# A change to a kernel

A Trainium2 kernel in raw Bass. Each change is traced through the code before it is run; then its result is given, and at the end why.

## The inputs

From the reference program:

~~~python
D_MODEL = 1024
BATCH = 1
SEQ = 512
DEPTH = 2
HEAD_DIM = 64
ROPE_THETA = 10000.0
NORM_EPS = 1e-6
BLOCK = 128
NEG_INF = -1e30
A_Q_HEADS = 8
A_KV_HEADS = 2
A_HALF_WINDOW = 128
B_GROUPS = ((128, 1), (512, 4), (2048, 16))
B_HEADS_PER_GROUP = 4
MOE_GROUPS = 4
EXPERTS_PER_GROUP = 8
N_EXPERTS = MOE_GROUPS * EXPERTS_PER_GROUP
EXPERT_TOP_K = 2
D_EXPERT = 256
MOE_CHUNK = 1024
A_Q_DIM = A_Q_HEADS * HEAD_DIM
A_KV_DIM = A_KV_HEADS * HEAD_DIM
B_DIM = B_HEADS_PER_GROUP * HEAD_DIM
IN_SPLITS = [A_Q_DIM, A_KV_DIM, A_KV_DIM] + [B_DIM] * (3 * len(B_GROUPS)) + [D_MODEL, D_MODEL]
D_IN = sum(IN_SPLITS)
IN_OFFSETS = [int(v) for v in np.cumsum(IN_SPLITS)[:-1]]
kernel_name = 'hybrid_gqa_dilated_hmoe_encoder'
_drawn_inputs = setup_inputs
def setup_inputs(seed: int = 0) -> dict:
    key = jax.random.key(seed)
    ks = jax.random.split(key, 16)
    f32 = jnp.float32
    nrm = lambda k, shape, scale: jax.random.normal(k, shape, f32) * scale
    return {
        'x': jax.random.normal(ks[0], (BATCH, SEQ, D_MODEL), f32),
        'attn_norm_g': 1.0 + nrm(ks[1], (DEPTH, D_MODEL), 0.01),
        'w_in': nrm(ks[2], (DEPTH, D_MODEL, D_IN), D_MODEL ** -0.5),
        'a_sink': nrm(ks[3], (DEPTH, A_Q_HEADS), 0.5),
        'w_branch_a': nrm(ks[4], (DEPTH, A_Q_DIM, D_MODEL), A_Q_DIM ** -0.5),
        'w_branch_b': nrm(ks[5], (DEPTH, B_DIM, D_MODEL), B_DIM ** -0.5),
        'w_out': nrm(ks[6], (DEPTH, D_MODEL, D_MODEL), D_MODEL ** -0.5),
        'ffn_norm_g': 1.0 + nrm(ks[7], (DEPTH, D_MODEL), 0.01),
        'w_router_group': nrm(ks[8], (DEPTH, D_MODEL, MOE_GROUPS), D_MODEL ** -0.5),
        'b_router_group': nrm(ks[9], (DEPTH, MOE_GROUPS), 0.01),
        'w_router_expert': nrm(ks[10], (DEPTH, D_MODEL, N_EXPERTS), D_MODEL ** -0.5),
        'b_router_expert': nrm(ks[11], (DEPTH, N_EXPERTS), 0.01),
        'w_exp_gate': nrm(ks[12], (DEPTH, N_EXPERTS, D_MODEL, D_EXPERT), D_MODEL ** -0.5),
        'w_exp_up': nrm(ks[13], (DEPTH, N_EXPERTS, D_MODEL, D_EXPERT), D_MODEL ** -0.5),
        'w_exp_down': nrm(ks[14], (DEPTH, N_EXPERTS, D_EXPERT, D_MODEL), D_EXPERT ** -0.5),
        'final_norm_g': 1.0 + nrm(ks[15], (D_MODEL,), 0.01),
    }
def setup_inputs(seed=0):
    import zlib
    import numpy as np
    out = dict(_drawn_inputs(seed))
    spreads = {}
    factors = {'attn_norm_g': 3.298,
     'a_sink': 64.0,
     'b_router_expert': 2.694,
     'final_norm_g': 32.805,
     'b_router_group': 6.032}
    for name, (base, spread) in spreads.items():
        noise = np.random.default_rng([zlib.crc32(name.encode()), seed]).standard_normal(out[name].shape)
        drawn = base * np.exp(spread * noise) if base else spread * noise
        out[name] = __import__('jax').numpy.asarray(drawn.astype(out[name].dtype))
    for name, factor in factors.items():
        out[name] = (out[name] * factor).astype(out[name].dtype)
    return out
~~~

## The kernel

This version passes the check below. Parts that the changes do not touch are left out, as marked.

~~~python
import math
from contextlib import ExitStack
import concourse.bass as bass
from concourse import mybir
FP32 = mybir.dt.float32
F32R = mybir.dt.float32r
BF16 = mybir.dt.bfloat16
I32 = mybir.dt.int32
U32 = mybir.dt.uint32
ALU = mybir.AluOpType
ACT = mybir.ActivationFunctionType
AX = mybir.AxisListType
P = 128
T = 512
TT = T // P
D = 1024
KD = D // P
DH = 64
EPS = 1e-6
SCALE = DH ** -0.5
NE = 32
NGRP = 4
EPG = NE // NGRP
# ... lines 24 to 32 stand in the diff
BLOCK_B = [(V, 0), (V, 1), (V, 2), (R, 0), (R, 1), (R, 2), (R, 3), (R, 4), (R, 5)]
BLOCKS = [BLOCK_A, BLOCK_B, BLOCK_B]
QKV = [(b, kind, idx) for b, blk in enumerate(BLOCKS) for kind, idx in blk]
NQ = len(QKV)
NGATE = 3 * KD
NOUT = 8
NT = NQ + NGATE + NOUT
# ... lines 40 to 43 left out
NSTEP_A, NSTEP_B = 16, 4
# ... lines 45 to 47 left out
    order, turned = [], [0]
# ... lines 49 to 54 left out
    order += [("turn", waiting.pop()), ("tile", nxt)]
# ... lines 56 to 60 left out
        last = nxt
# ... lines 62 to 75 left out
ORDER = attention_order()
K_ORDER = [6, 7, 0, 1, 2, 3, 4, 5]
C_COS, C_SIN, C_ID, C_TRI, C_ONE, C_IOTA = 0, 512, 1024, 1152, 1280, 1408
C_TOK = C_IOTA + CAP
C_THR = C_TOK + 8
C_END = C_THR + 8
MA, MB = 3 * P, T + 2 * P
# ... lines 83 to 88 stand in the diff
        return -(-n // 32) * 32
    KB = 1024
    base = after(nc.sbuf_base)
    R_X, R_C, R_W, R_H, R_Q, R_S = (base + n * KB for n in (0, 16, 31, 79, 135, 183))
# ... lines 93 to 101 left out
    g_col = par[:, KD * NLOG + NLOG:KD * NLOG + NLOG + KD]
# ... lines 103 to 114 stand in the diff
    o_lo = at("o_lo", R_H + 44 * KB, [6, T], F32R)
    qk_a = at("qk_a", R_Q, [5, T], FP32)
# ... lines 117 to 125 left out
    m_hi = at("m_hi", R_Q, [KD, T], F32R)
    m_lo = at("m_lo", R_Q + 16 * KB, [KD, T], F32R)
# ... lines 128 to 150 stand in the diff
        return cst[:, a:a + n]
    ident = c(C_ID, P)
    _w = [0]
    def word(n, *shape):
        a = _w[0]
        _w[0] += n
        v = rt[:, a:a + n]
        if len(shape) == 2:
            v = v.rearrange("p (a b) -> p a b", b=shape[1])
        if len(shape) == 3:
# ... lines 161 to 167 stand in the diff
    top_g = word(TT * 8, TT, 8)
    idx_g = word(TT * 8, TT, 8)
# ... lines 170 to 177 left out
    oh8 = word(TT * 2 * EPG, TT, 2, EPG)
# ... lines 179 to 191 stand in the diff
    nm2 = small[:, 32:36]
    rsum = small[:, 36:40]
# ... lines 194 to 196 left out
    with ctx:
        bank = [ctx.enter_context(nc.psum_tensor(f"bank{i}", [P, T], FP32)) for i in range(8)]
        def sem(name):
            return ctx.enter_context(nc.semaphore(name))
        def sems(*names):
            return [sem(n) for n in names]
        cst_ld, par_ld, gr_ld = sems("cst_ld", "par_ld", "gr_ld")
        x_ld = sems(*(f"x_ld{t}" for t in range(TT)))
        raw_ld = sems("raw_ld0", "raw_ld1")
        hi_ok, lo_ok, w_used = sems("hi_ok", "lo_ok", "w_used")
        x_ok, sq_ok, ms_ok, rt_ok, rs_ok, xn_ok, xt_ok = sems("x_ok", "sq_ok", "ms_ok", "rt_ok", "rs_ok", "xn_ok", "xt_ok")
        hhi_ok, hlo_ok = sems("hhi_ok", "hlo_ok")
        pj_act, pj_dve, sn_ok, rope_ok, vt_ok, v_ok = sems("pj_act", "pj_dve", "sn_ok", "rope_ok", "vt_ok", "v_ok")
        sw_ld = sems("sw_ld0", "sw_ld1")
        sc_ok, mx_ok, ex_ok, pr_ok, tr_ok = sems("sc_ok", "mx_ok", "ex_ok", "pr_ok", "tr_ok")
        pta_ok, ptd_ok, pv_ok, ohi_ok, olo_ok = sems("pta_ok", "ptd_ok", "pv_ok", "ohi_ok", "olo_ok")
# ... lines 213 to 236 stand in the diff
                (("sp", nc.sync), ("act", nc.scalar), ("pe", nc.tensor), ("dve", nc.vector), ("pool", nc.gpsimd))}
# ... lines 238 to 242 left out
        def hold(eng, s, value):
            eng.wait_ge(s, value)
            eng.sem_inc(held[eng.engine], 1)
# ... lines 246 to 254 left out
        def _(sp):
            for t in range(TT):
                sp.dma_start(x[:, t, :], x_in[t * P:(t + 1) * P, :]).then_inc(x_ld[t], 16)
            def load_tile(l, i):
                if i >= 2:
                    need(sp, hi_ok, l * NT + i - 1)
                    need(sp, lo_ok, l * NT + i - 1)
                else:
# ... lines 263 to 282 stand in the diff
                    return
                r = ROPES[i]
                hold(sp, pj_act, l * NQ + i + 1)
                if r >= 2:
                    sp.wait_ge(rope_ok, l * ROPES[NQ] + r - 1)
                for q in range(4):
                    sp.dma_start(swp[q * 32:q * 32 + 32, r % 2, :], pj[(q ^ 1) * 32:(q ^ 1) * 32 + 32, r % 2, :]).then_inc(sw_ld[r % 2], 16)
            with sp.Fori(0, L) as l:
                for i in range(NT):
                    if 4 <= i < NQ + 4:
                        swap_halves(l, i - 4)
                    load_tile(l, i)
# ... lines 295 to 312 stand in the diff
                    sp.dma_start(dn[0][:, :, :, :].rearrange("p e k n -> p e (k n)"),
# ... lines 314 to 321 stand in the diff
                        sp.dma_start(yld[:, k, t, :], y_rows[k * T + t * P:k * T + (t + 1) * P, :]).then_inc(yl_ld[k][t], 16)
            for t in range(TT):
                sp.wait_ge(fin_ok, t + 1)
                sp.dma_start(out[t * P:(t + 1) * P, :], yld[:, 1, t, :]).then_inc(out_st, 16)
            sp.wait_ge(out_st, TT * 16)
# ... lines 327 to 330 left out
        def _(pe):
# ... lines 332 to 340 left out
            def project(dst, i, k0=0, src=(h_hi, h_lo), kn=KD):
                for k in range(kn):
                    last = three(dst, wt(i, k0 + k), (src[0][:, k, :], src[1][:, k, :]), k == 0, k == kn - 1)
                return last
# ... lines 345 to 352 stand in the diff
                    pe.wait_ge(xn_ok, l * TT + t + 1)
# ... lines 354 to 528 left out
                pe.wait_ge(rk_ok, l + 1)
# ... lines 530 to 621 stand in the diff
                    down(0, ov_dn)
                    pe.wait_ge(ov_y, q + 1)
                overflow(pe, l, more_experts)
        @block.scalar
# ... lines 626 to 633 stand in the diff
                if i >= 2:
                    act.wait_ge(w_used, l * NT + it * 6 + i - 1)
                run(w_hi[i % 2][:, :], raw[:, i % 2, :], ACT.Copy).then_inc(hi_ok, 1)
            def square(t, l):
                act.wait_ge(x_ok, l * TT + t + 1)
# ... lines 639 to 654 left out
            with act.Fori(0, L) as l:
# ... lines 656 to 744 left out
                def copy_xtr(t, l=l):
                    act.wait_ge(xtr_ok, l * TT + t + 1)
                    run(xtr[:, 0:4, t * P:(t + 1) * P], bank[2 * (t % 2)][:, :].rearrange("p (k n) -> p k n", k=4),
                        ACT.Copy).then_inc(xtra_ok, 1)
# ... lines 749 to 751 left out
                for t in range(TT):
# ... lines 753 to 760 stand in the diff
                run(ge, ge, ACT.Exp).then_inc(ra_ok, 1)
# ... lines 762 to 798 stand in the diff
            square(TT - 1, L)
# ... lines 800 to 803 left out
        def _(dve):
            v = nc.vector
            tt, ts, stt = v.tensor_tensor, v.tensor_scalar, v.scalar_tensor_tensor
# ... lines 807 to 813 left out
            v.memset(rounds_i[0:1, :], 0)
# ... lines 815 to 821 stand in the diff
            def split_lo(l, i, it=0):
                need(dve, hi_ok, l * NT + it * 6 + i + 1)
                tt(w_lo[i % 2][:, :], raw[:, i % 2, :], w_hi[i % 2][:, :].bitcast(FP32), ALU.subtract).then_inc(lo_ok, 1)
            def mean(t, n):
                one = slice(t, t + 1)
                dve.wait_ge(sq_ok, n + 1)
                ts(ms[:, one], ss[:, one], 1.0 / D, EPS, ALU.mult, ALU.add).then_inc(ms_ok, 1)
            def rstd(one, n):
# ... lines 830 to 835 left out
                v.drain()
                ts(nt2[:, one], nt2[:, one], -0.5, 1.5, ALU.mult, ALU.add)
# ... lines 838 to 846 stand in the diff
                if t:
                    mean(t - 1, t - 1)
                    rstd(slice(t - 1, t), t - 1).then_inc(rs_ok, 1)
            masks_in()
            v.drain()
            with dve.Fori(0, L) as l:
# ... lines 853 to 963 left out
                for i in range(NQ + NGATE + 3, NT):
                    split_lo(l, i)
                    if i == NQ + NGATE + 5:
# ... lines 967 to 973 stand in the diff
                for t in range(TT):
# ... lines 975 to 1051 left out
                v.drain()
                ts(rankm, rankm, -NEVER, None, ALU.add)
# ... lines 1054 to 1104 stand in the diff
                v.drain()
                v.tensor_copy(rounds_i[0:1, bass.ds(2 * l, 2)], rounds_f[0:1, :])
                v.drain()
# ... lines 1108 to 1160 stand in the diff
            rstd(slice(TT - 1, TT), 2 * L * TT + TT - 1).then_inc(rs_ok, 1)
# ... lines 1162 to 1164 left out
        def _(pool):
# ... lines 1166 to 1170 left out
            with pool.Fori(0, L) as l:
# ... lines 1172 to 1188 left out
                with pool.Fori(0, KD // 2) as it:
                    for half in range(2):
                        n = l * KD + it * 2 + half
                        need(pool, br_ok, n + 2)
                        g.tensor_tensor(mab[:, half, 0, :], mab[:, half, 0, :], mab[:, half, 1, :], ALU.add).then_inc(sum_ok, 1)
                        pool.wait_ge(mhi_ok, n + 1)
                        g.tensor_tensor(m_lo[:, bass.ds(it * 2 + half, 1), :].rearrange("p o n -> p (o n)"), mab[:, half, 0, :],
# ... lines 1196 to 1220 stand in the diff
    cos, sin = np.cos(ang).T.astype(np.float32), np.sin(ang).T.astype(np.float32)
# ... lines 1222 to 1225 left out
    k[:, C_TRI:C_TRI + P] = np.triu(np.ones((P, P)), 1)
# ... lines 1227 to 1234 stand in the diff
    ma = np.where(np.abs(np.arange(-P, 2 * P)[None, :] - q) <= 128, 0.0, off)
# ... lines 1236 to 1241 left out
def lay_out(np, w):
    w_in, L = w["w_in"], w["w_in"].shape[0]
# ... lines 1244 to 1248 left out
    for i, (b, kind, idx) in enumerate(QKV):
# ... lines 1250 to 1273 left out
    def up(a):
        return a.reshape(L, NE, KD, P, FE).transpose(0, 1, 3, 2, 4)
    gu_w = np.concatenate([up(w["w_exp_gate"]), up(w["w_exp_up"])], axis=-1).reshape(L * PAIRS, 2, P, KD * 2 * FE)
    dn_w = w["w_exp_down"].reshape(L, NE, 2, P, D).transpose(0, 1, 3, 2, 4).reshape(L * PAIRS, 2, P, 2 * D)
# ... lines 1278 to 1282 left out
    order = [h for j in range(4) for h in (j, j + 4)]
# ... lines 1284 to 1291 stand in the diff
    import concourse.bacc as bacc
# ... lines 1293 to 1302 left out
~~~

## The check

Each version is built for the chip and then run in the instruction-level simulator with its race detector on. The run must end, and the outputs must be finite and agree with the reference within bounds. A version can fail by a data race, a semaphore race, a deadlock, NaN or inf, wrong values, a read of memory that it has not written, or a refusal by the build. The simulator fills memory that was never written with NaN and refuses most reads of bytes that still belong to an earlier tile.

## Change 1, to the kernel above

~~~diff
--- before.py
+++ after.py
@@ -24,9 +24,10 @@
 FE = 256
 CAP = 64
 PAIRS = NE // 2
-BIG = 4096.0
 NEVER = 1000.0
 NLOG = NGRP + NE
+RING = 3
+MORE_AT = {s: sum(1 for n in range(2, PAIRS) if n % RING == s) for s in range(RING)}
 PARAMS = KD * NLOG + NLOG + 2 * KD + 8
 V, R = "v", "rope"
 BLOCK_A = [(V, 0), (R, 4), (R, 0), (R, 1), (R, 2), (R, 3)]
@@ -83,6 +84,7 @@
 def hybrid_encoder(nc, x_in, stream, gu_w, dn_w, params, g_rows, consts, masks, out):
     L = stream.shape[0]
     y_rows = nc.dram_tensor("y_rows", (2 * T, D), FP32, kind="Internal").ap()
+    h2_rows = nc.dram_tensor("h2_rows", (T, D), FP32, kind="Internal").ap()
     def at(name, offset, shape, dt):
         return nc.alloc_sbuf_tensor_at(name, [P, *shape], dt, offset=offset)
     def after(n):
@@ -103,12 +105,15 @@
     g2_col = par[:, KD * NLOG + NLOG + KD:KD * NLOG + NLOG + 2 * KD]
     sink = par[:, PARAMS - 8:PARAMS]
     nsink = at("nsink", o, [8], FP32); o = after(o + 32)
+    info = at("info", o, [TT, 2, NE], F32R); o = after(o + 4 * TT * 2 * NE)
+    idx_y = at("idx_y", o, [PAIRS], I32); o = after(o + 4 * PAIRS)
+    idx_h = at("idx_h", o, [PAIRS], I32); o = after(o + 4 * PAIRS)
     small = at("small", o, [288], FP32); o = after(o + 4 * 288)
     gl8 = small[:, 96:128].rearrange("p (t n) -> p t n", n=8)
     cum = small[:, 128:288].rearrange("p (t n) -> p t n", n=NE)
-    assert o <= R_W, o
-    gu = [at("gu0", R_W, [2, KD, 2 * FE], FP32), at("gu1", R_H, [2, KD, 2 * FE], FP32)]
-    dn = [at("dn0", R_W + 32 * KB, [2, 2, D], FP32), at("dn1", R_H + 32 * KB, [2, 2, D], FP32)]
+    assert o <= R_C + 15 * KB - 64, o
+    gu = [at(f"gu{i}", r, [2, KD, 2 * FE], FP32) for i, r in enumerate((R_W, R_H, R_Q))]
+    dn = [at(f"dn{i}", r + 32 * KB, [2, 2, D], FP32) for i, r in enumerate((R_W, R_H, R_Q))]
     h_hi = at("h_hi", R_H, [KD, T], F32R)
     h_lo = at("h_lo", R_H + 16 * KB, [KD, T], F32R)
     o_hi = at("o_hi", R_H + 32 * KB, [6, T], F32R)
@@ -128,23 +133,21 @@
     sg = at("sg", R_Q + 32 * KB, [2, 2, T], FP32)
     mab = at("mab", R_Q + 40 * KB, [2, 2, T], FP32)
     xn = at("xn", R_Q, [TT, D], FP32)
-    h2_hi = at("h2_hi", R_Q, [TT, D], F32R)
-    h2_lo = at("h2_lo", R_Q + 16 * KB, [TT, D], F32R)
-    yb = at("yb", R_Q + 32 * KB, [2, D], FP32)
-    xn2 = yb
-    junk = at("junk", R_Q + 44 * KB, [2, D], BF16)
     g_row = at("g_row", R_Q + 40 * KB, [D], FP32)
-    sel = at("sel", R_Q + 40 * KB, [2, TT, P], F32R)
-    z = at("z", R_Q + 44 * KB, [FE], FP32)
-    zt = at("zt", R_Q + 45 * KB, [2, P], FP32)
-    sil = at("sil", R_Q + 46 * KB, [FE], FP32)
     yld = at("yld", R_Q, [2, TT, D], FP32)
     raw = at("raw", R_S, [2, 1024], FP32)
     w_hi = [at(f"w_hi{i}", R_S + (8 + 8 * i) * KB, [1024], F32R) for i in range(2)]
     w_lo = [at(f"w_lo{i}", R_S + (12 + 8 * i) * KB, [1024], F32R) for i in range(2)]
     xtr = at("xtr", R_S + 8 * KB, [KD, T], FP32)
     xg = at("xg", R_S + 8 * KB, [D], FP32)
-    xgt = at("xgt", R_S + 12 * KB, [KD, P], FP32)
+    yb = at("yb", R_S + 12 * KB, [D], FP32)
+    xgt = at("xgt", R_H + 48 * KB, [2, KD, P], FP32)
+    xn2 = [at(f"xn2_{t}", R_H + 48 * KB + 4 * KB * t, [D], FP32) for t in range(2)] + [at("xn2_2", R_S, [D], FP32)]
+    z = at("z", R_S, [FE], FP32)
+    zt = at("zt", R_S + 1 * KB, [2, P], FP32)
+    sil = at("sil", R_S + 2 * KB, [FE], FP32)
+    junk = at("junk", R_S + 4 * KB, [2, D], BF16)
+    sel = at("sel", R_S + 4 * KB, [2, TT, P], F32R)
     rt = at("rt", R_S + 16 * KB, [2048], FP32)
     mask_f32 = at("mask_f32", R_W, [MA + TT * T + 2 * P], FP32)
     def c(a, n):
@@ -161,7 +164,7 @@
             v = v.rearrange("p (a b c) -> p a b c", b=shape[1], c=shape[2])
         return v
     rankm = word(TT * NE, TT, NE)
-    info = word(TT * 2 * NE, TT, 2, NE)
+    wts = word(TT * 8, TT, 8)
     elog = word(TT * NE, TT, NE)
     lgt = word(T)
     lsc = word(TT * NLOG, TT, NLOG)
@@ -179,13 +182,10 @@
     asg = word(TT * NE, TT, NE)
     rtmp = elog
     ge = word(TT * NGRP, TT, NGRP)
-    wts = word(TT * 8, TT, 8)
     assert _w[0] <= 2048, _w[0]
     more = small[:, 40:48]
     rounds_f = small[:, 48:50]
     rounds_i = at("rounds_i", R_C + 15 * KB - 64, [2 * 4], I32)
-    idx_row = at("idx_row", R_C + 15 * KB - 32, [2], I32)
-    wslot = small[:, 52:54]
     ss, ms, rs = small[:, 0:4], small[:, 4:8], small[:, 8:12]
     nt1, nt2 = small[:, 12:16], small[:, 16:20]
     nmx, den, es = small[:, 20:24], small[:, 24:28], small[:, 28:32]
@@ -213,24 +213,21 @@
         sig_ok, br_ok, sum_ok, mhi_ok, mlo_ok = sems("sig_ok", "br_ok", "sum_ok", "mhi_ok", "mlo_ok")
         om_ok, xo_ok = sems("om_ok", "xo_ok")
         xtr_ok, xtra_ok, xtrd_ok = sems("xtr_ok", "xtra_ok", "xtrd_ok")
-        h2_ok, h2hi_ok, h2lo_ok = sems("h2_ok", "h2hi_ok", "h2lo_ok")
+        h2_ok, h2_st0, h2_st = sems("h2_ok", "h2_st0", "h2_st")
         lgt_ok, lgs_ok, lg_ok, rd_ok, ra_ok, rk_ok, lgd_ok, route_ok = sems(
             "lgt_ok", "lgs_ok", "lg_ok", "rd_ok", "ra_ok", "rk_ok", "lgd_ok", "route_ok")
-        piece_ld = sem("piece_ld")
-        gu_ld, dn_ld = sems("gu_ld0", "gu_ld1"), sems("dn_ld0", "dn_ld1")
-        sel_ok, ga_ok, xga_ok, xgd_ok, xgt_ok, xta_ok, xtd_ok = sems(
-            "sel_ok", "ga_ok", "xga_ok", "xgd_ok", "xgt_ok", "xta_ok", "xtd_ok")
+        first_gu, first_dn = sems("first_gu0", "first_gu1"), sems("first_dn0", "first_dn1")
+        gu_ld, dn_ld = sems(*(f"gu_ld{i}" for i in range(RING))), sems(*(f"dn_ld{i}" for i in range(RING)))
+        sel_ok, inf_ok, ix_ok, xg_ld, xgt_ok, xtd_ok = sems("sel_ok", "inf_ok", "ix_ok", "xg_ld", "xgt_ok", "xtd_ok")
         gu_ok, sil_ok, z_ok, zt_ok, zte_ok, dn_ok, ya_ok, yd_ok = sems(
             "gu_ok", "sil_ok", "z_ok", "zt_ok", "zte_ok", "dn_ok", "ya_ok", "yd_ok")
-        inf_ok, ix_ok = sems("inf_ok", "ix_ok")
-        ysc = sems("ysc0", "ysc1")
+        ysc = sem("ysc")
         yl_ld = [sems(*(f"yl_ld{k}_{t}" for t in range(TT))) for k in range(2)]
         fin_ok, out_st = sems("fin_ok", "out_st")
-        ov_ld, ov_sel, ov_inf, ov_ga, ov_xg, ov_xt, ov_xe, ov_gu, ov_sil, ov_z, ov_zt, ov_ze, ov_dn, ov_y, ov_sc = sems(
-            *("ov_" + n for n in ("ld", "sel", "inf", "ga", "xg", "xt", "xe", "gu", "sil", "z", "zt", "ze", "dn", "y", "sc")))
-        ahead = {hi_ok: 1, lo_ok: 1, dn_ok: 1, z_ok: 1, ya_ok: 1, yd_ok: 1, sig_ok: 1, br_ok: 1, mlo_ok: 1, pv_ok: 1,
-                 mx_ok: 1, ysc[0]: 16, ysc[1]: 16, ov_sc: 16}
-        MASK_PARTS = ((ysc[0], 0, MA), (ysc[1], MA, MA + 2 * T), (ov_sc, MA + 2 * T, MA + TT * T + 2 * P))
+        ov_ld, ov_sel, ov_inf, ov_ix, ov_ga, ov_xt, ov_xe, ov_gu, ov_sil, ov_z, ov_zt, ov_ze, ov_dn, ov_y, ov_sc = sems(
+            *("ov_" + n for n in ("ld", "sel", "inf", "ix", "ga", "xt", "xe", "gu", "sil", "z", "zt", "ze", "dn", "y", "sc")))
+        ahead = {hi_ok: 1, lo_ok: 1, sig_ok: 1, br_ok: 1, mlo_ok: 1, pv_ok: 1, mx_ok: 1, ysc: 16, xg_ld: 16, ov_sc: 16}
+        MASK_PARTS = ((ysc, 0, MA), (xg_ld, MA, MA + 2 * T), (ov_sc, MA + 2 * T, MA + TT * T + 2 * P))
         def need(eng, s, value):
             eng.wait_ge(s, value + ahead[s])
         held = {e.engine: sem(f"held_{n}") for n, e in
@@ -263,20 +260,23 @@
                     need(sp, hi_ok, l * NT)
                     need(sp, lo_ok, l * NT)
                 sp.dma_start(raw[:, i % 2, :], stream[bass.ds(l, 1), i, :, :].rearrange("o p n -> p (o n)")).then_inc(raw_ld[i % 2], 16)
-            def load_gu(l, p, s):
+            def load_gu(l, p):
+                s = p % RING
                 sp.dma_start(gu[s][:, :, :, :].rearrange("p e k n -> p e (k n)"),
                              gu_w[bass.ds(l * PAIRS + p, 1), :, :, :].rearrange("o e p n -> p (o e) n")).then_inc(gu_ld[s], 16)
-            def load_dn(l, p, s):
+            def load_dn(l, p):
+                s = p % RING
                 sp.dma_start(dn[s][:, :, :, :].rearrange("p e k n -> p e (k n)"),
                              dn_w[bass.ds(l * PAIRS + p, 1), :, :, :].rearrange("o e p n -> p (o e) n")).then_inc(dn_ld[s], 16)
-            def load_piece(l, n):
+            def load_piece(l, p, n):
                 if n < 8:
                     e, k = divmod(n, 4)
-                    dst, src = gu[0][:, e, 2 * k:2 * k + 2, :].rearrange("p k n -> p (k n)"), gu_w[bass.ds(l * PAIRS, 1), e, :, k * D:(k + 1) * D]
+                    dst, src = gu[p][:, e, 2 * k:2 * k + 2, :].rearrange("p k n -> p (k n)"), gu_w[bass.ds(l * PAIRS + p, 1), e, :, k * D:(k + 1) * D]
+                    done = first_gu[p]
                 else:
                     e, f = divmod(n - 8, 2)
-                    dst, src = dn[0][:, e, f, :], dn_w[bass.ds(l * PAIRS, 1), e, :, f * D:(f + 1) * D]
-                done = {7: gu_ld[0], 11: dn_ld[0]}.get(n, piece_ld)
+                    dst, src = dn[p][:, e, f, :], dn_w[bass.ds(l * PAIRS + p, 1), e, :, f * D:(f + 1) * D]
+                    done = first_dn[p]
                 sp.dma_start(dst, src.rearrange("o p n -> p (o n)")).then_inc(done, 16)
             def swap_halves(l, i):
                 if QKV[i][1] == V:
@@ -295,18 +295,22 @@
                     if i == NQ + 3:
                         need(sp, pv_ok, (l + 1) * STEPS)
                     if NQ + 3 <= i < NQ + 3 + 12:
-                        load_piece(l, i - NQ - 3)
-                sp.wait_ge(w_used, l * NT + NQ + NGATE)
-                load_gu(l, 1, 1)
-                load_dn(l, 1, 1)
-                with sp.Fori(1, PAIRS // 2) as it:
-                    for s in range(2):
-                        sp.wait_ge(gu_ok, l * PAIRS + 2 * it + s - 1)
-                        load_gu(l, 2 * it + s, s)
-                        need(sp, dn_ok, l * PAIRS + 2 * it + s - 1)
-                        load_dn(l, 2 * it + s, s)
+                        load_piece(l, 0, i - NQ - 3)
+                    if i == NQ + NGATE + 2:
+                        sp.wait_ge(w_used, l * NT + NQ + NGATE)
+                    if NQ + NGATE + 2 <= i < NQ + NGATE + 6:
+                        for n in range(3):
+                            load_piece(l, 1, 3 * (i - NQ - NGATE - 2) + n)
+                sp.wait_ge(w_used, (l + 1) * NT)
+                for p in range(2, PAIRS):
+                    if p >= RING:
+                        sp.wait_ge(gu_ok, l * PAIRS + p - RING + 1)
+                    load_gu(l, p)
+                    if p >= RING:
+                        sp.wait_ge(dn_ok, l * PAIRS + p - RING + 1)
+                    load_dn(l, p)
                 def more_experts(r, p, q):
-                    need(sp, dn_ok, (l + 1) * PAIRS)
+                    sp.wait_ge(dn_ok, (l + 1) * PAIRS)
                     need(sp, ov_sc, q * 16)
                     sp.dma_start(gu[0][:, :, :, :].rearrange("p e k n -> p e (k n)"),
                                  gu_w[bass.ds(l * PAIRS + p, 1), :, :, :].rearrange("o e p n -> p (o e) n")).then_inc(ov_ld, 16)
@@ -314,8 +318,7 @@
                                  dn_w[bass.ds(l * PAIRS + p, 1), :, :, :].rearrange("o e p n -> p (o e) n")).then_inc(ov_ld, 16)
                 overflow(sp, l, more_experts)
                 total = sp.value_load(rounds_i[0:1, bass.ds(2 * l + 3, 1)], min_val=0, max_val=7 * PAIRS * 2)
-                for s in range(2):
-                    need(sp, ysc[s], (l + 1) * PAIRS * 8)
+                need(sp, ysc, (l + 1) * PAIRS * 16)
                 need(sp, ov_sc, total * 16)
                 for t in range(TT):
                     for k in range(2):
@@ -345,8 +348,7 @@
             def keep_busy(dst, times):
                 for _ in range(times):
                     mm(dst, ident, c(C_COS, dst.shape[-1]), start=True, stop=True)
-            for s in (dn_ok, pv_ok):
-                pe.sem_inc(s, ahead[s])
+            pe.sem_inc(pv_ok, ahead[pv_ok])
             pe.wait_ge(cst_ld, 16)
             with pe.Fori(0, L) as l:
                 for t in range(TT):
@@ -530,92 +532,84 @@
                 mm(bank[6][:, 0:(TT + 1) * NE], c(C_ONE, P), cum[:, :, :], start=True, stop=False)
                 mm(bank[6][:, 0:TT * NE], c(C_TRI, P), asg[:, :, :], start=False, stop=True).then_inc(lgd_ok, 1)
                 keep_busy(bank[7][:, :], 2)
-                def gather(s, e0, info_done, done):
-                    read_info(s, e0, info_done)
-                    gather_rows(s, done)
-                def read_info(s, e0, info_done):
+                def read_info(s, e0, done):
                     for t in range(TT):
-                        last = mm(bank[5][:, 2 * P:2 * P + 4], sel[:, s, t, :].bitcast(FP32), info[:, t, :, bass.ds(e0, 2)],
+                        last = mm(bank[7][:, 0:4], sel[:, s, t, :], info[:, t, :, bass.ds(e0, 2)],
                                   start=t == 0, stop=t == TT - 1)
-                    last.then_inc(info_done, 1)
-                def gather_rows(s, done):
-                    for t in range(TT):
-                        for half in range(2):
-                            for n, part in enumerate((h2_hi, h2_lo)):
-                                last = mm(bank[half][:, :], sel[:, s, t, :], part[:, t, half * T:(half + 1) * T],
-                                          start=t == 0 and n == 0, stop=t == TT - 1 and n == 1)
                     last.then_inc(done, 1)
                 def turn(done):
                     for k in range(KD):
                         last = nc.tensor.transpose(bank[2 + k // 4][:, (k % 4) * P:(k % 4 + 1) * P], xg[:, k * P:(k + 1) * P], ident)
                     last.then_inc(done, 1)
-                def up(s, done):
+                def up(b, x_s, w_s, done):
                     for k in range(KD):
                         for e in range(2):
-                            last = mm(bank[4][e * CAP:(e + 1) * CAP, :], xgt[:, k, e * CAP:(e + 1) * CAP], gu[s][:, e, k, :],
+                            last = mm(bank[b][e * CAP:(e + 1) * CAP, :], xgt[:, x_s, k, e * CAP:(e + 1) * CAP], gu[w_s][:, e, k, :],
                                       start=k == 0, stop=k == KD - 1)
                     last.then_inc(done, 1)
                 def turn_z(done):
                     for f in range(2):
-                        last = nc.tensor.transpose(bank[5][:, f * P:(f + 1) * P], z[:, f * P:(f + 1) * P], ident)
+                        last = nc.tensor.transpose(bank[6][:, f * P:(f + 1) * P], z[:, f * P:(f + 1) * P], ident)
                     last.then_inc(done, 1)
-                def down(s, done):
+                def down(w_s, done):
                     for half in range(2):
                         for f in range(2):
                             for e in range(2):
-                                last = mm(bank[6 + half][e * CAP:(e + 1) * CAP, :], zt[:, f, e * CAP:(e + 1) * CAP],
-                                          dn[s][:, e, f, half * T:(half + 1) * T], start=f == 0, stop=f == 1)
+                                last = mm(bank[4 + half][e * CAP:(e + 1) * CAP, :], zt[:, f, e * CAP:(e + 1) * CAP],
+                                          dn[w_s][:, e, f, half * T:(half + 1) * T], start=f == 0, stop=f == 1)
                     last.then_inc(done, 1)
                 n0 = l * PAIRS
-                pe.wait_ge(piece_ld, (l + 1) * 10 * 16)
-                pe.wait_ge(sel_ok, n0 + 1)
-                pe.wait_ge(h2lo_ok, l * TT + TT)
-                gather_rows(0, ga_ok)
+                def landed(first, later, n):
+                    if n < 2:
+                        pe.wait_ge(first[n], (l + 1) * (8 if first is first_gu else 4) * 16)
+                    else:
+                        nth = sum(1 for p in range(2, n) if p % RING == n % RING)
+                        pe.wait_ge(later[n % RING], (l * MORE_AT[n % RING] + nth + 1) * 16)
+                def where(n):
+                    pe.wait_ge(sel_ok, n0 + n + 1)
+                    if n:
+                        pe.wait_ge(ix_ok, n0 + n)
+                    read_info(n % 2, 2 * n, inf_ok)
+                def rows_in(n):
+                    need(pe, xg_ld, (n0 + n + 1) * 16)
+                    if n:
+                        pe.wait_ge(xtd_ok, n0 + n)
+                    turn(xgt_ok)
+                def down_pair(n):
+                    pe.wait_ge(zte_ok, n0 + n + 1)
+                    landed(first_dn, dn_ld, n)
+                    if n:
+                        pe.wait_ge(ya_ok, n0 + n)
+                        pe.wait_ge(yd_ok, n0 + n)
+                    down(n % RING, dn_ok)
                 pe.wait_ge(route_ok, l + 1)
-                read_info(0, 0, inf_ok)
-                keep_busy(bank[7][:, :], 1)
-                pe.wait_ge(xga_ok, n0 + 1)
-                pe.wait_ge(xgd_ok, n0 + 1)
-                turn(xgt_ok)
-                keep_busy(bank[7][:, :], 1)
-                def pair(it, s, last_pair=False):
-                    n = n0 + 2 * it + s
-                    pe.wait_ge(xta_ok, n + 1)
-                    pe.wait_ge(xtd_ok, n + 1)
-                    pe.wait_ge(gu_ld[s], (l * (PAIRS // 2) + it + 1) * 16)
-                    need(pe, z_ok, n)
-                    up(s, gu_ok)
-                    if not last_pair:
-                        pe.wait_ge(sel_ok, n + 2)
-                        gather(1 - s, 2 * (2 * it + s + 1), inf_ok, ga_ok)
-                    need(pe, z_ok, n + 1)
-                    if not last_pair:
-                        pe.wait_ge(ix_ok, n + 2)
+                where(0)
+                where(1)
+                keep_busy(bank[6][:, :], 4)
+                rows_in(0)
+                for n in range(PAIRS):
+                    pe.wait_ge(xtd_ok, n0 + n + 1)
+                    landed(first_gu, gu_ld, n)
+                    up(n % 2, n % 2, n % RING, gu_ok)
+                    if n + 1 < PAIRS:
+                        rows_in(n + 1)
+                    if n:
+                        down_pair(n - 1)
+                    pe.wait_ge(z_ok, n0 + n + 1)
                     turn_z(zt_ok)
-                    if not last_pair:
-                        pe.wait_ge(xga_ok, n + 2)
-                        pe.wait_ge(xgd_ok, n + 2)
-                        turn(xgt_ok)
-                    pe.wait_ge(zte_ok, n + 1)
-                    pe.wait_ge(dn_ld[s], (l * (PAIRS // 2) + it + 1) * 16)
-                    need(pe, ya_ok, n)
-                    need(pe, yd_ok, n)
-                    down(s, dn_ok)
-                with pe.Fori(0, PAIRS // 2 - 1) as it:
-                    pair(it, 0)
-                    pair(it, 1)
-                pair(PAIRS // 2 - 1, 0)
-                pair(PAIRS // 2 - 1, 1, True)
+                    if n + 2 < PAIRS:
+                        where(n + 2)
+                down_pair(PAIRS - 1)
                 def more_experts(r, p, q):
-                    need(pe, ya_ok, n0 + PAIRS)
-                    need(pe, yd_ok, n0 + PAIRS)
+                    pe.wait_ge(ya_ok, n0 + PAIRS)
+                    pe.wait_ge(yd_ok, n0 + PAIRS)
                     pe.wait_ge(ov_sel, q + 1)
-                    gather(0, 2 * p, ov_inf, ov_ga)
-                    pe.wait_ge(ov_xg, q + 1)
+                    read_info(0, 2 * p, ov_inf)
+                    pe.wait_ge(ov_ga, (q + 1) * 16)
                     turn(ov_xt)
                     pe.wait_ge(ov_xe, q + 1)
                     pe.wait_ge(ov_ld, (q + 1) * 32)
-                    up(0, ov_gu)
+                    up(0, 0, 0, ov_gu)
                     pe.wait_ge(ov_z, q + 1)
                     turn_z(ov_zt)
                     pe.wait_ge(ov_ze, q + 1)
@@ -626,8 +620,7 @@
         def _(act):
             run = nc.scalar.activation
             act.dma_start(cst[:, :], consts).then_inc(cst_ld, 16)
-            for s in (hi_ok, ya_ok):
-                act.sem_inc(s, ahead[s])
+            act.sem_inc(hi_ok, ahead[hi_ok])
             act.sem_inc(sig_ok, ahead[sig_ok] + 2)
             def split_hi(l, i, it=0):
                 act.wait_ge(raw_ld[i % 2], (l * (NT // 2) + it * 3 + i // 2 + 1) * 16)
@@ -753,8 +746,6 @@
                     if t == TT - 1:
                         act.wait_ge(lgt_ok, l + 1)
                         run(lgt[0:NLOG, :], bank[4][0:NLOG, :], ACT.Copy).then_inc(lgs_ok, 1)
-                    act.wait_ge(h2_ok, l * TT + t + 1)
-                    run(h2_hi[:, t, :], xn2[:, t % 2, :], ACT.Copy).then_inc(h2hi_ok, 1)
                     if t + 2 < TT:
                         copy_xtr(t + 2)
                 act.wait_ge(rd_ok, 2 * l + 1)
@@ -762,37 +753,21 @@
                 act.wait_ge(rd_ok, 2 * l + 2)
                 run(wts[:, :, 3:4], wts[:, :, 2:3], ACT.Exp).then_inc(ra_ok, 1)
                 n0 = l * PAIRS
-                def first_half(n):
-                    act.wait_ge(ga_ok, n + 1)
-                    run(xg[:, 0:T], bank[0][:, :], ACT.Copy).then_inc(xga_ok, 1)
-                def turned(n):
-                    act.wait_ge(xgt_ok, n + 1)
-                    run(xgt[:, 0:4, :], bank[2][:, :].rearrange("p (k n) -> p k n", k=4), ACT.Copy).then_inc(xta_ok, 1)
-                def pair(it, s, last_pair=False):
-                    n = n0 + 2 * it + s
-                    act.wait_ge(gu_ok, n + 1)
-                    run(sil[:, :], bank[4][:, 0:FE], ACT.Silu).then_inc(sil_ok, 1)
-                    if not last_pair:
-                        first_half(n + 1)
-                    act.wait_ge(zt_ok, n + 1)
-                    need(act, dn_ok, n)
-                    run(zt[:, :, :], bank[5][:, 0:FE].rearrange("p (f n) -> p f n", f=2), ACT.Copy).then_inc(zte_ok, 1)
-                    if not last_pair:
-                        turned(n + 1)
-                    need(act, dn_ok, n + 1)
-                    act.wait_ge(ix_ok, n + 1)
-                    need(act, ysc[s], (l * (PAIRS // 2) + it) * 16)
-                    run(yb[:, s, 0:T], bank[6][:, :], ACT.Identity, scale=wslot[:, s:s + 1]).then_inc(ya_ok, 1)
-                first_half(n0)
-                turned(n0)
-                with act.Fori(0, PAIRS // 2 - 1) as it:
-                    pair(it, 0)
-                    pair(it, 1)
-                pair(PAIRS // 2 - 1, 0)
-                pair(PAIRS // 2 - 1, 1, True)
+                def y_half(n):
+                    act.wait_ge(dn_ok, n0 + n + 1)
+                    need(act, ysc, (n0 + n) * 16)
+                    run(yb[:, 0:T], bank[4][:, :], ACT.Copy).then_inc(ya_ok, 1)
+                for n in range(PAIRS):
+                    act.wait_ge(gu_ok, n0 + n + 1)
+                    run(sil[:, :], bank[n % 2][:, 0:FE], ACT.Silu).then_inc(sil_ok, 1)
+                    if n:
+                        y_half(n - 1)
+                    act.wait_ge(zt_ok, n0 + n + 1)
+                    run(zt[:, :, :], bank[6][:, 0:FE].rearrange("p (f n) -> p f n", f=2), ACT.Copy).then_inc(zte_ok, 1)
+                y_half(PAIRS - 1)
                 def more_experts(r, p, q):
                     act.wait_ge(ov_gu, q + 1)
-                    run(sil[:, :], bank[4][:, 0:FE], ACT.Silu).then_inc(ov_sil, 1)
+                    run(sil[:, :], bank[0][:, 0:FE], ACT.Silu).then_inc(ov_sil, 1)
                 overflow(act, l, more_experts)
                 load_table()
                 norm(l + 1)
@@ -815,7 +790,8 @@
             v.memset(gl8, -3.0e38)
             v.memset(cum[:, 0:1, :], 0.0)
             v.memset(rounds_f[:, :], 0.0)
-            for s in (lo_ok, z_ok, yd_ok, mx_ok):
+            ts(info[:, :, 1, :], c(C_TOK + TT, TT).rearrange("p (t o) -> p t o", o=1).to_broadcast([P, TT, NE]), 0.0, None, ALU.add)
+            for s in (lo_ok, mx_ok):
                 dve.sem_inc(s, ahead[s])
             dve.sem_inc(br_ok, ahead[br_ok] + 1)
             v.drain()
@@ -838,9 +814,9 @@
                 v.drain()
                 return tt(rs[:, one], nt1[:, one], nt2[:, one], ALU.mult)
             def h2_tile(t, l):
-                if t >= 2:
-                    dve.wait_ge(h2lo_ok, l * TT + t - 1)
-                stt(xn2[:, t % 2, :], x[:, t, :], rs[:, t:t + 1], g_row[:, :], ALU.mult, ALU.mult).then_inc(h2_ok, 1)
+                if t == 3:
+                    dve.wait_ge(h2_st0, (l + 1) * 16)
+                ts(xn2[t % 3][:, :], x[:, t, :], rs[:, t:t + 1], None, ALU.mult).then_inc(h2_ok, 1)
             for t in range(TT):
                 dve.wait_ge(x_ld[t], 16)
                 dve.sem_inc(x_ok, 1)
@@ -967,7 +943,6 @@
                         dve.wait_ge(w_used, l * NT + NQ + NGATE + 4)
                         for t in range(TT):
                             tt(x[:, t, 0:T], x[:, t, 0:T], bank[t][:, :], ALU.add).then_inc(xo_ok, 1)
-                dve.wait_ge(gr_ld, (l + 1) * 16)
                 def copy_xtr(t, l=l):
                     dve.wait_ge(xtr_ok, l * TT + t + 1)
                     v.tensor_copy(xtr[:, 4:8, t * P:(t + 1) * P], bank[2 * (t % 2) + 1][:, :].rearrange("p (k n) -> p k n", k=4)).then_inc(xtrd_ok, 1)
@@ -1054,51 +1029,32 @@
                 tt(wts[:, :, 7:8], wts[:, :, 6:7], wts[:, :, 3:4], ALU.mult)
                 v.drain()
                 n0 = l * PAIRS
-                def choose(s, e0, done, shift=None):
+                def choose(s, e0, done):
                     src = rankm[:, :, bass.ds(e0, 2)]
                     for t in range(TT):
                         last = tt(sel[:, s, t, :].rearrange("p (e n) -> p e n", e=2),
                                   c(C_IOTA, CAP).rearrange("p (o n) -> p o n", o=1).to_broadcast([P, 2, CAP]),
                                   src[:, t, :].rearrange("p (e o) -> p e o", o=1).to_broadcast([P, 2, CAP]), ALU.is_equal)
                     last.then_inc(done, 1)
-                def slots(s):
-                    at0 = 2 * P
+                def slots(n, done):
                     for e in range(2):
                         rows = slice(e * CAP, (e + 1) * CAP)
-                        v.tensor_copy(wslot[rows, s:s + 1], bank[5][rows, at0 + e:at0 + e + 1])
-                        last = ts(idx_row[rows, s:s + 1], bank[5][rows, at0 + 2 + e:at0 + 3 + e], BIG, None, ALU.add)
-                    return last
-                def second_half(n, s):
-                    dve.wait_ge(ga_ok, n + 1)
-                    v.tensor_copy(xg[:, T:D], bank[1][:, :]).then_inc(xgd_ok, 1)
-                def turned(n):
-                    dve.wait_ge(xgt_ok, n + 1)
-                    v.tensor_copy(xgt[:, 4:8, :], bank[3][:, :].rearrange("p (k n) -> p k n", k=4)).then_inc(xtd_ok, 1)
-                def pair(it, s, left=2):
-                    n = n0 + 2 * it + s
-                    dve.wait_ge(sil_ok, n + 1)
-                    tt(z[:, :], bank[4][:, FE:2 * FE], sil[:, :], ALU.mult).then_inc(z_ok, 1)
-                    if left >= 1:
-                        dve.wait_ge(inf_ok, n + 2)
-                        need(dve, ysc[1 - s], (l * (PAIRS // 2) + it + s) * 16)
-                        slots(1 - s).then_inc(ix_ok, 1)
-                        second_half(n + 1, 1 - s)
-                        turned(n + 1)
-                    if left >= 2:
-                        choose(s, 2 * (2 * it + s + 2), sel_ok)
-                    need(dve, dn_ok, n + 1)
-                    need(dve, ysc[s], (l * (PAIRS // 2) + it) * 16)
-                    ts(yb[:, s, T:D], bank[7][:, :], wslot[:, s:s + 1], None, ALU.mult).then_inc(yd_ok, 1)
+                        ts(idx_h[rows, n:n + 1], bank[7][rows, 2 + e:3 + e], float(T), None, ALU.add)
+                        last = ts(idx_y[rows, n:n + 1], bank[7][rows, e:e + 1], float(2 * T), None, ALU.add)
+                    last.then_inc(done, 1)
+                def turned(s, done):
+                    for kh in range(2):
+                        k4 = slice(4 * kh, 4 * kh + 4)
+                        last = tt(xgt[:, s, k4, :], bank[2 + kh][:, :].rearrange("p (k n) -> p k n", k=4),
+                                  g2_col[:, k4].rearrange("p (k o) -> p k o", o=1).to_broadcast([P, 4, P]), ALU.mult)
+                    last.then_inc(done, 1)
+                def y_half(n):
+                    dve.wait_ge(dn_ok, n0 + n + 1)
+                    need(dve, ysc, (n0 + n) * 16)
+                    v.tensor_copy(yb[:, T:D], bank[5][:, :]).then_inc(yd_ok, 1)
                 choose(0, 0, sel_ok)
                 choose(1, 2, sel_ok)
-                tok = c(C_TOK, 8)
-                for which, (a1, a2) in enumerate(((wts[:, :, 6:7], wts[:, :, 7:8]),
-                                                  (tok[:, 0:TT].rearrange("p (t o) -> p t o", o=1), tok[:, TT:2 * TT].rearrange("p (t o) -> p t o", o=1)))):
-                    tt(info[:, :, which, :], one, a1.to_broadcast([P, TT, NE]), ALU.mult)
-                    tt(rtmp, two_, a2.to_broadcast([P, TT, NE]), ALU.mult)
-                    v.drain()
-                    tt(info[:, :, which, :], info[:, :, which, :], rtmp, ALU.add)
-                    v.drain()
+                stt(info[:, :, 0, :], two_, float(T), c(C_TOK, TT).rearrange("p (t o) -> p t o", o=1).to_broadcast([P, TT, NE]), ALU.mult, ALU.add)
                 ts(more[:, 0:7], c(C_THR, 7), cnt_s[:, 0:1], None, ALU.is_lt)
                 v.drain()
                 v.tensor_reduce(rounds_f[:, 0:1], more[:, 0:7], AX.X, ALU.add)
@@ -1108,53 +1064,58 @@
                 stt(rounds_f[:, 1:2], rounds_f[:, 0:1], float(PAIRS), rounds_f[:, 1:2], ALU.mult, ALU.add)
                 v.drain()
                 v.tensor_copy(rounds_i[0:1, bass.ds(2 * l + 3, 1)], rounds_f[0:1, 1:2]).then_inc(route_ok, 1)
-                dve.wait_ge(inf_ok, n0 + 1)
-                slots(0).then_inc(ix_ok, 1)
-                second_half(n0, 0)
-                turned(n0)
-                with dve.Fori(0, PAIRS // 2 - 1) as it:
-                    pair(it, 0)
-                    pair(it, 1)
-                pair(PAIRS // 2 - 1, 0, 1)
-                pair(PAIRS // 2 - 1, 1, 0)
+                for n in range(2):
+                    dve.wait_ge(inf_ok, n0 + n + 1)
+                    slots(n, ix_ok)
+                dve.wait_ge(xgt_ok, n0 + 1)
+                turned(0, xtd_ok)
+                for n in range(PAIRS):
+                    if n + 2 < PAIRS:
+                        choose(n % 2, 2 * (n + 2), sel_ok)
+                    dve.wait_ge(sil_ok, n0 + n + 1)
+                    tt(z[:, :], bank[n % 2][:, FE:2 * FE], sil[:, :], ALU.mult).then_inc(z_ok, 1)
+                    if n + 1 < PAIRS:
+                        dve.wait_ge(xgt_ok, n0 + n + 2)
+                        turned((n + 1) % 2, xtd_ok)
+                    if n:
+                        y_half(n - 1)
+                    if n + 2 < PAIRS:
+                        dve.wait_ge(inf_ok, n0 + n + 3)
+                        slots(n + 2, ix_ok)
+                y_half(PAIRS - 1)
                 def more_experts(r, p, q):
                     with dve.If(p == 0):
                         ts(rankm, rankm, -float(CAP), None, ALU.add)
                         v.drain()
-                    need(dve, ysc[0], (l + 1) * (PAIRS // 2) * 16)
-                    need(dve, ysc[1], (l + 1) * (PAIRS // 2) * 16)
+                    need(dve, ysc, (l + 1) * PAIRS * 16)
                     need(dve, ov_sc, q * 16)
                     choose(0, 2 * p, ov_sel)
-                    dve.wait_ge(ov_ga, q + 1)
-                    v.tensor_copy(xg[:, 0:T], bank[0][:, :])
-                    slots(0)
-                    v.tensor_copy(xg[:, T:D], bank[1][:, :]).then_inc(ov_xg, 1)
+                    dve.wait_ge(ov_inf, q + 1)
+                    slots(0, ov_ix)
                     dve.wait_ge(ov_xt, q + 1)
-                    for kh in range(2):
-                        last = v.tensor_copy(xgt[:, 4 * kh:4 * kh + 4, :], bank[2 + kh][:, :].rearrange("p (k n) -> p k n", k=4))
-                    last.then_inc(ov_xe, 1)
+                    turned(0, ov_xe)
                     dve.wait_ge(ov_sil, q + 1)
-                    tt(z[:, :], bank[4][:, FE:2 * FE], sil[:, :], ALU.mult).then_inc(ov_z, 1)
+                    tt(z[:, :], bank[0][:, FE:2 * FE], sil[:, :], ALU.mult).then_inc(ov_z, 1)
                     dve.wait_ge(ov_zt, q + 1)
-                    v.tensor_copy(zt[:, :, :], bank[5][:, 0:FE].rearrange("p (f n) -> p f n", f=2)).then_inc(ov_ze, 1)
+                    v.tensor_copy(zt[:, :, :], bank[6][:, 0:FE].rearrange("p (f n) -> p f n", f=2)).then_inc(ov_ze, 1)
                     dve.wait_ge(ov_dn, q + 1)
-                    ts(yb[:, 0, 0:T], bank[6][:, :], wslot[:, 0:1], None, ALU.mult)
-                    ts(yb[:, 0, T:D], bank[7][:, :], wslot[:, 0:1], None, ALU.mult).then_inc(ov_y, 1)
+                    v.tensor_copy(yb[:, 0:T], bank[4][:, :])
+                    v.tensor_copy(yb[:, T:D], bank[5][:, :]).then_inc(ov_y, 1)
                 overflow(dve, l, more_experts)
                 for t in range(TT):
                     dve.wait_ge(yl_ld[0][t], (l + 1) * 16)
-                    tt(x[:, t, :], x[:, t, :], yld[:, 0, t, :], ALU.add)
+                    stt(x[:, t, :], yld[:, 0, t, :], wts[:, t, 6:7], x[:, t, :], ALU.mult, ALU.add)
                     if t:
                         mean(t - 1, (2 * l + 2) * TT + t - 1)
                     v.drain()
                     dve.wait_ge(yl_ld[1][t], (l + 1) * 16)
-                    tt(x[:, t, :], x[:, t, :], yld[:, 1, t, :], ALU.add).then_inc(x_ok, 1)
+                    stt(x[:, t, :], yld[:, 1, t, :], wts[:, t, 7:8], x[:, t, :], ALU.mult, ALU.add).then_inc(x_ok, 1)
                     if t:
                         rstd(slice(t - 1, t), (2 * l + 2) * TT + t - 1).then_inc(rs_ok, 1)
             def final(t):
                 dve.wait_ge(xn_ok, L * TT + t + 1)
                 tt(yld[:, 1, t, :], xn[:, t, :], g_row[:, :], ALU.mult).then_inc(fin_ok, 1)
-            dve.wait_ge(gr_ld, (L + 1) * 16)
+            dve.wait_ge(gr_ld, 16)
             final(0)
             mean(TT - 1, 2 * L * TT + TT - 1)
             final(1)
@@ -1196,25 +1157,40 @@
                                         m_hi[:, bass.ds(it * 2 + half, 1), :].bitcast(FP32).rearrange("p o n -> p (o n)"),
                                         ALU.subtract).then_inc(mlo_ok, 1)
                 need(pool, mlo_ok, l * KD + KD + 1)
-                pool.dma_start(g_row[:, :], g_rows[bass.ds(l, 1), :, :].rearrange("o p n -> p (o n)")).then_inc(gr_ld, 16)
-                for t in range(TT):
-                    pool.wait_ge(h2hi_ok, l * TT + t + 1)
-                    g.tensor_tensor(h2_lo[:, t, :], xn2[:, t % 2, :], h2_hi[:, t, :].bitcast(FP32), ALU.subtract).then_inc(h2lo_ok, 1)
-                def scatter(s, done):
-                    pool.indirect_dma_start(out=y_rows[:, :], out_offset=bass.IndirectOffsetOnAxis(ap=idx_row[:, s:s + 1].bitcast(U32), axis=0),
-                                            in_=yb[:, s, :], in_offset=None, bounds_check=2 * T - 1, oob_is_err=False).then_inc(done, 16)
-                with pool.Fori(0, PAIRS // 2) as it:
-                    for s in range(2):
-                        n = l * PAIRS + it * 2 + s
-                        need(pool, ya_ok, n + 1)
-                        hold(pool, yd_ok, n + 1 + ahead[yd_ok])
-                        scatter(s, ysc[s])
+                for t in range(TT):
+                    hold(pool, h2_ok, l * TT + t + 1)
+                    pool.dma_start(h2_rows[t * P:(t + 1) * P, :], xn2[t % 3][:, :]).then_inc(h2_st0 if t == 0 else h2_st, 16)
+                n0 = l * PAIRS
+                def gather(n, done):
+                    pool.indirect_dma_start(out=xg[:, :], out_offset=None, in_=h2_rows[:, :],
+                                            in_offset=bass.IndirectOffsetOnAxis(ap=idx_h[:, n:n + 1].bitcast(U32), axis=0),
+                                            bounds_check=T - 1, oob_is_err=False).then_inc(done, 16)
+                def scatter(n, done):
+                    pool.indirect_dma_start(out=y_rows[:, :], out_offset=bass.IndirectOffsetOnAxis(ap=idx_y[:, n:n + 1].bitcast(U32), axis=0),
+                                            in_=yb[:, :], in_offset=None, bounds_check=2 * T - 1, oob_is_err=False).then_inc(done, 16)
+                pool.wait_ge(h2_st0, (l + 1) * 16)
+                pool.wait_ge(h2_st, (l + 1) * 3 * 16)
+                for n in range(PAIRS):
+                    if n:
+                        pool.wait_ge(xgt_ok, n0 + n)
+                    hold(pool, ix_ok, n0 + n + 1)
+                    gather(n, xg_ld)
+                    if n >= 2:
+                        pool.wait_ge(ya_ok, n0 + n - 1)
+                        hold(pool, yd_ok, n0 + n - 1)
+                        scatter(n - 2, ysc)
+                for n in range(PAIRS - 2, PAIRS):
+                    pool.wait_ge(ya_ok, n0 + n + 1)
+                    hold(pool, yd_ok, n0 + n + 1)
+                    scatter(n, ysc)
                 def more_experts(r, p, q):
+                    hold(pool, ov_ix, q + 1)
+                    gather(0, ov_ga)
                     hold(pool, ov_y, q + 1)
                     scatter(0, ov_sc)
                 overflow(pool, l, more_experts)
             pool.wait_ge(x_ok, L * TT + 1)
-            pool.dma_start(g_row[:, :], g_rows[L, :, :]).then_inc(gr_ld, 16)
+            pool.dma_start(g_row[:, :], g_rows).then_inc(gr_ld, 16)
 def constants(np):
     inv = (1.0 / (np.float32(10000.0) ** (np.arange(0, DH, 2, dtype=np.float32) / np.float32(DH)))).astype(np.float32)
     ang = (np.arange(T, dtype=np.float32)[:, None] * inv[None, :]).astype(np.float32)
@@ -1227,8 +1203,8 @@
     k[:, C_ONE:C_ONE + P] = 1.0
     k[:, C_IOTA:C_IOTA + CAP] = np.arange(CAP)
     tok = np.arange(T).reshape(TT, P).T
-    k[:, C_TOK:C_TOK + TT] = tok - BIG
-    k[:, C_TOK + TT:C_TOK + 2 * TT] = tok + T - BIG
+    k[:, C_TOK:C_TOK + TT] = tok - 2 * T
+    k[:, C_TOK + TT:C_TOK + 2 * TT] = tok - T
     k[:, C_THR:C_THR + 7] = CAP * np.arange(1, 8)
     q = np.arange(P)[:, None]
     off = -1e30
@@ -1284,8 +1260,7 @@
     sink = np.broadcast_to(w["a_sink"][:, None, order], (L, P, 8))
     g2_col = w["ffn_norm_g"].reshape(L, KD, P).transpose(0, 2, 1)
     params = np.concatenate([router, bias, g_col, g2_col, sink], axis=-1)
-    g_rows = np.concatenate([w["ffn_norm_g"], w["final_norm_g"][None]])
-    g_rows = np.broadcast_to(g_rows[:, None, :], (L + 1, P, D))
+    g_rows = np.broadcast_to(w["final_norm_g"][None, :], (P, D))
     return [np.ascontiguousarray(a) for a in (w["x"].reshape(T, D), stream, gu_w, dn_w, params, g_rows)]
 def kernel(**inputs):
     import numpy as np
~~~

### Trace

1. Hunks in order.
- Constants: `BIG` goes; `RING = 3` and `MORE_AT` come.
- A DRAM buffer `h2_rows` is added.
- `info`, `idx_y` and `idx_h` go into the R_C region, under a new assert.
- `gu`/`dn` become three slots at R_W, R_H and R_Q.
- `xn2`, `yb`, `xgt`, `z`, `zt`, `sil`, `junk` and `sel` move to R_H+48K or R_S; `h2_hi`/`h2_lo` go.
- `wts` takes the place of `info` in `rt`.
- Semaphores are renamed; `ahead` shrinks and gains `xg_ld`.
- SP: pieces for pairs 0 and 1, then ring loads.
- PE, ACT, DVE: the expert loop is unrolled, with new banks and an indirect gather on Pool.
- Gate weights are applied at the final add, `g2_col` in `turned`, and `g_rows` holds one row set.

2. Does R_C hold the additions? cst is 1488 words, 5952 bytes. params is 348 words, 1392 bytes. The additions are 32 + 1024 + 64 + 64, and `small` is 1152. These sum to 9680 bytes. If lines 93 to 101 hold a bf16 mask of 2688 columns (5376 bytes), the sum is 15056 against 15296. Those lines are left out; nothing printed exceeds the limit.

3. R_H and R_Q. Each slot is 32K + 16K = 48K. R_H spans 56K, so 48K to 56K holds `xgt` (8 KiB) and `xn2[0..1]`. R_Q spans 48K exactly. `o_lo` reaches R_H+56K, but its projection is over before w_out, and `h2_tile` follows that. `xgt` is first written by `turned(0)` after `xgt_ok`, which follows `xg_ld`, which Pool issues after both `h2_st0` and `h2_st`. The stores of `xn2` have landed by then.

4. Early loads. Pieces of pair 1 start at i = 50 after `w_used` reaches l*56 + 48, so h and o are consumed. Trips 50 to 53 issue n = 0..11. Counts are 8 and 4 DMAs, and `landed` waits (l+1)*8*16 and (l+1)*4*16, full counts. Ring loads start after `w_used` (l+1)*56, when m_hi and m_lo are read. MORE_AT is 5, 4, 5 for slots 0, 1, 2. For n = 4, nth = 0 and the wait is l*4+1; for n = 15, slot 0, earlier ones are 3, 6, 9, 12, so nth = 4 and the wait is l*5+5. Reuse at p waits `gu_ok` and `dn_ok` for p-3. Counts agree.

5. Indices. Slot 0 of `info` is `two_*512 + tok - 1024`, plus 1024: tok for the first choice, tok + 512 for the second. Slot 1 is tok - 512, plus 512: tok. An empty slot gives 512 and 1024, above both bounds, so gather and scatter skip it. What does a skipped row of `xg` hold? R_S+8K was just xtr, two full k rows, finite; later it is an earlier gather. No NaN enters `ident` products. F32R operands are 0/1 and small integers, written through F32R tiles by DVE. info[:, :, 1, :] is written once before the loop in R_C, and no printed line writes over it.

6. Pipeline, first trips. PE: where(0); where(1) waits `ix_ok` 1, given after DVE's slots(0). Pool gathers 0 on ix 1, then gather 1 on xgt 1 and ix 2. At n = 0 PE does up(0) in bank 0, rows_in(1), z 1, turn_z, where(2). where(2) needs sel 3, chosen at the head of DVE's n = 0, and ix 2. At n = 1: up(1) in bank 1, and rows_in(2) needs gather 2, hence xgt 2 and ix 3. DVE gives ix 3 at the end of n = 0, after inf 3 from where(2). Then down_pair(0) runs, both y halves follow, and Pool scatters 0 after gather 2. Nothing is circular.

7. Middle trip n = 7. up(7) writes bank 1, whose z(5) was awaited by PE at trip 5. turn(8) waits xtd 8. down(6) waits ya 6 and yd 6, so banks 4 and 5 are free. zt(7) is written by ACT after y_half(6), which awaited dn 7. `z` is overwritten only after up of the same pair, behind the earlier turn_z in PE order. xgt slot 0 is rewritten after turn(8), which follows up(7) and so up(6). Bank 7 is rewritten in where(9) after ix 9. `yb` waits `ysc` 6*16 plus 16. The bank guards hold.

8. Last trips. n = 14 and 15 have no where; down_pair(15) comes after the loop, and Pool's tail scatters 14 and 15. SP then waits `ysc` (l+1)*256 + 16, where the first 16 are the mask load. `xg_ld` has the same extra 16, matched by `need` in rows_in. Overflow follows: choose, ov_inf, slots, ov_ix, gather, ov_xt, in one chain, with `ov_sc` guarding reuse.

9. Is `sel` overwritten early? DVE trip n writes sel[n%2] for n+2, having awaited inf n+1 at trip n-2 or before the loop. It closes.

10. `wts` is now read after the experts: `wts[:, t, 6:7]` in the final adds. It lies at R_S+16K+512 bytes, under `w_hi[1]`. Could the next layer's `split_hi(l, 1)` on ACT write it first? ACT runs `norm(l + 1)` before the next trip. Whether `square(TT - 1, l)`, which waits for all four `x_ok`, precedes that split stands in left-out lines 656 on. The order after the loop, `square(TT - 1, L)` first, suits a safe order, but does not prove it.

11. `junk` at R_S+4K lies on `raw[1]`. The reload of tile 1 waits only `hi_ok` and `lo_ok` at l*NT, so a layer-start square that writes `junk` would meet that DMA. The output operand of `square` is in line 639, left out. In the FFN norm, all raw tiles are split before x is complete, so `junk` is safe there. No printed line shows another use.

12. The final row: Pool loads `g_row` after x_ok L*TT+1, when dn[2] is finished; DVE waits `gr_ld` 16. `turned` multiplies by `g2_col`, replacing the old row gain. `stt` operands are two SBUF tensors starting at partition 0 and a [P,1] scalar, legal.

13. Weighing: counts, banks and indices close on printed lines. The riskiest new access is `junk` over `raw[1]`, then `wts` under `w_hi[1]`; both would be data races, and both turn on unseen lines. The riskiest printed access, the single `xg`, closes with Pool's `pool.wait_ge(xgt_ok, n0 + n)`. The forecast is a pass, with a data race as the alternative.

Verdict before the run: it passes the check (chance of passing: 62 in 100).

### Result

The version passed the check. It also gave the right result on a Trainium2 chip.

## Why change 1 passed

A near version failed with a data race:

~~~text
PsumBankConflict: PSUM bank conflict (core 0): Activation READ(bank6) and the earlier PE WRITE(bank6) both use PSUM bank 6, partitions 0-31, and nothing orders them: the earlier instruction is PE instruction #1938 and engine Activation is only synchronized with PE instructions through #1934.
Prior Instruction I-3510 :  PE Matmult out=[dt.float32@bank6_set+256:[[512, 128], [1, 4]]] in=[dt.float32r@info_56_set+196:[[256, 128], [32, 2], [1, 2]], dt.float32r@sel_105_set+384:[[1024, 128], [1, 128]]] start_tensor_calc=False stop_tensor_calc=True tile_size=(128, 128) tile_position=(0, 0)  update:S[inf_ok]++1
[cut]
~~~

From that version to this one:

~~~diff
--- before.py
+++ after.py
@@ -535,5 +535,5 @@
                 def read_info(s, e0, done):
                     for t in range(TT):
-                        last = mm(bank[6][:, 2 * P:2 * P + 4], sel[:, s, t, :], info[:, t, :, bass.ds(e0, 2)],
+                        last = mm(bank[7][:, 0:4], sel[:, s, t, :], info[:, t, :, bass.ds(e0, 2)],
                                   start=t == 0, stop=t == TT - 1)
                     last.then_inc(done, 1)
@@ -586,5 +586,5 @@
                 where(0)
                 where(1)
-                keep_busy(bank[7][:, :], 4)
+                keep_busy(bank[6][:, :], 4)
                 rows_in(0)
                 for n in range(PAIRS):
@@ -1039,7 +1039,7 @@
                 def slots(n, done):
                     for e in range(2):
-                        rows, at0 = slice(e * CAP, (e + 1) * CAP), 2 * P + e
-                        ts(idx_h[rows, n:n + 1], bank[6][rows, at0 + 2:at0 + 3], float(T), None, ALU.add)
-                        last = ts(idx_y[rows, n:n + 1], bank[6][rows, at0:at0 + 1], float(2 * T), None, ALU.add)
+                        rows = slice(e * CAP, (e + 1) * CAP)
+                        ts(idx_h[rows, n:n + 1], bank[7][rows, 2 + e:3 + e], float(T), None, ALU.add)
+                        last = ts(idx_y[rows, n:n + 1], bank[7][rows, e:e + 1], float(2 * T), None, ALU.add)
                     last.then_inc(done, 1)
                 def turned(s, done):
@@ -1159,5 +1159,5 @@
                 need(pool, mlo_ok, l * KD + KD + 1)
                 for t in range(TT):
-                    pool.wait_ge(h2_ok, l * TT + t + 1)
+                    hold(pool, h2_ok, l * TT + t + 1)
                     pool.dma_start(h2_rows[t * P:(t + 1) * P, :], xn2[t % 3][:, :]).then_inc(h2_st0 if t == 0 else h2_st, 16)
                 n0 = l * PAIRS
~~~

The place most likely to break is PSUM bank 6. In each trip but the last two PE runs `turn_z(zt_ok)` into bank 6 and then `where(n + 2)` at once, while ACT may still be copying bank 6 into `zt`. The deciding rule, from the PSUM skill page and the message, is that two engines must not touch one bank and quadrant unordered, even at disjoint columns.

In this version `read_info` writes `bank[7][:, 0:4]`. Only DVE's `slots` reads it, and `pe.wait_ge(ix_ok, n0 + n)` orders the next write. Bank 6's own reuse is covered because `down_pair(n - 1)` waits `zte_ok` before the next `turn_z`.

The near version wrote `bank[6][:, 2 * P:2 * P + 4]`. The message names that matmul (`bank6_set+256`, updating `inf_ok`) and an ACT read of bank 6, synchronized only through PE #1934. #1938 is four later, the four matmuls of `read_info`. The ACT instruction is not printed; it is likely the `zt` copy.

`keep_busy` moved to bank 6 as well. Left on bank 7 after `where(1)`, it could overwrite slot data before DVE reads it (not run).

The trace in hindsight. The forecast was right. Step 7 decided it, with "Bank 7 is rewritten in where(9) after ix 9". It closed the new bank's reuse, but never asked whether `where` could meet ACT's read of bank 6, the near version's fault, nor quoted the `zte_ok` wait as bank 6's guard.

Step 2 lists the 32 bytes of `nsink`, which the change does not add, among the additions; its sum still holds. 

Steps 2, 10 and 11 rested on left-out lines. The build settles the space in step 2. The race detector found no race from `wts` under `w_hi[1]` or `junk` over `raw[1]`, so the passing version shows neither in the simulator. On the chip, the one result shown is a right output.

To carry over. When an unrolled pipeline puts a small matmul result into a bank that also carries another engine's operand, check each PE write against every pending read of that whole bank, not of those columns.
